# A change to a kernel

A Trainium2 kernel in raw Bass. Each change is traced through the code before it is run; then its result is given, and at the end why.

## The inputs

From the reference program:

~~~python
D_MODEL = 1024
BATCH = 1
SEQ = 256
DEPTH = 1
MEM_LEN = 256
NSA_HEAD_DIM = 64
NSA_WIDTH = D_MODEL // 2
NSA_HEADS = NSA_WIDTH // NSA_HEAD_DIM
NSA_KV_GROUPS = 2
NSA_Q_PER_KV = NSA_HEADS // NSA_KV_GROUPS
CMP_BLOCK = 32
CMP_STRIDE = 16
CMP_HIDDEN = 2 * NSA_HEAD_DIM
SLC_BLOCK = 64
SLC_TOPN = 16
SLC_QBLOCK = 64
WIN = 512
WIN_QBLOCK = 128
FORCE_SCORE = 1e4
HG_DK = 128
HG_DV = HG_DK
HG_HEADS = (D_MODEL - NSA_WIDTH) // HG_DK
HG_CHUNK = 64
XA_HEADS = 4
XA_HEAD_DIM = D_MODEL // XA_HEADS
PEER_HEADS = 8
PEER_NKEYS = 128
PEER_N_EXPERTS = PEER_NKEYS * PEER_NKEYS
PEER_DKEY = 128
PEER_TOPK = 16
PEER_TOKEN_BLOCK = 128
IN_SPLITS = (NSA_WIDTH,) + (NSA_KV_GROUPS * NSA_HEAD_DIM,) * 6 + (NSA_HEADS * 3,) + (HG_HEADS * HG_DK, HG_HEADS * HG_DK, HG_HEADS * HG_DV, HG_HEADS * HG_DV)
IN_COLS = sum(IN_SPLITS)
LN_EPS = 1e-5
NEG_INF = -1e30
DEEPNORM_ALPHA = (2.0 * DEPTH) ** 0.25
DEEPNORM_BETA = (8.0 * DEPTH) ** -0.25
_drawn_inputs = setup_inputs
def setup_inputs(seed: int = 0) -> dict:
    key = jax.random.key(seed)
    ks = jax.random.split(key, 18)
    def nrm(k, shape, scale):
        return jax.random.normal(k, shape, jnp.float32) * scale
    D = D_MODEL
    return {
        'x': nrm(ks[0], (BATCH, SEQ, D), 1.0),
        'mem': nrm(ks[1], (BATCH, MEM_LEN, D), 1.0),
        'w_in': nrm(ks[2], (DEPTH, D, IN_COLS), D ** -0.5),
        'cmp_pos': nrm(ks[3], (DEPTH, 2, CMP_BLOCK, NSA_HEAD_DIM), 0.1),
        'cmp_w1': nrm(ks[4], (DEPTH, 2, CMP_BLOCK * NSA_HEAD_DIM, CMP_HIDDEN), (CMP_BLOCK * NSA_HEAD_DIM) ** -0.5),
        'cmp_w2': nrm(ks[5], (DEPTH, 2, CMP_HIDDEN, NSA_HEAD_DIM), CMP_HIDDEN ** -0.5),
        'hgrn_lb_logits': nrm(ks[6], (DEPTH + 1, HG_HEADS, HG_DK), 0.5),
        'hgrn_norm_w': 1.0 + nrm(ks[7], (DEPTH, HG_HEADS, HG_DV), 0.02),
        'w_out': nrm(ks[8], (DEPTH, D, D), D ** -0.5 * DEEPNORM_BETA),
        'xa_wq': nrm(ks[9], (DEPTH, D, D), D ** -0.5),
        'xa_wkv': nrm(ks[10], (DEPTH, D, 2 * D), D ** -0.5),
        'xa_wo': nrm(ks[11], (DEPTH, D, D), D ** -0.5 * DEEPNORM_BETA),
        'peer_wq': nrm(ks[12], (DEPTH, D, PEER_HEADS * PEER_DKEY), D ** -0.5),
        'peer_subkeys': nrm(ks[13], (DEPTH, PEER_HEADS, 2, PEER_NKEYS, PEER_DKEY // 2), (PEER_DKEY // 2) ** -0.5),
        'peer_down': nrm(ks[14], (DEPTH, PEER_N_EXPERTS, D), D ** -0.5),
        'peer_up': nrm(ks[15], (DEPTH, PEER_N_EXPERTS, D), DEEPNORM_BETA),
        'ln_g': 1.0 + nrm(ks[16], (DEPTH, 3, D), 0.02),
        'ln_b': nrm(ks[17], (DEPTH, 3, D), 0.02),
    }
def setup_inputs(seed=0):
    import zlib
    import numpy as np
    out = dict(_drawn_inputs(seed))
    spreads = {}
    factors = {'hgrn_norm_w': 3.239}
    for name, (base, spread) in spreads.items():
        noise = np.random.default_rng([zlib.crc32(name.encode()), seed]).standard_normal(out[name].shape)
        drawn = base * np.exp(spread * noise) if base else spread * noise
        out[name] = jnp.asarray(drawn.astype(out[name].dtype))
    for name, factor in factors.items():
        out[name] = (out[name] * factor).astype(out[name].dtype)
    return out
~~~

## The kernel

This version passes the check below. Parts that the changes do not touch are left out, as marked.

~~~python
import numpy as np
import concourse.bass as bass
import concourse.mybir as mybir
FP32 = mybir.dt.float32
F32R = mybir.dt.float32r
BF16 = mybir.dt.bfloat16
F16 = mybir.dt.float16
U32 = mybir.dt.uint32
U16 = mybir.dt.uint16
ACT = mybir.ActivationFunctionType
ALU = mybir.AluOpType
AX = mybir.AxisListType
P = 128
D = 1024
S = 256
NT = S // P
KD = D // P
HD = 64
NH = 8
G = 2
REP = NH // G
CB, CS = 32, 16
NC = (S - CB) // CS + 1
HH = 4
XH = 4
PH = 8
TOPK = 16
NK = 128
E_TILES = NK * NK // P
ALPHA = 2.0 ** 0.25
EPS = 1e-5
VG = 2 * P + 3 * NH
RUNS = [("kc", "T", 0, 1), ("vc", "T", 0, 1), ("ks", "T", 0, 1), ("kw", "T", 0, 1), ("q", "T", 0, 4),
# ... lines 34 to 36 left out
CROSS_TILES = [(0, 0), (1, 0), (0, 2), (0, 4), (0, 6), (1, 2), (1, 4), (1, 6)]
JOINT = 3
def plan():
    tiles, at, use = [], {}, 0
    for name, kind, i0, count in RUNS:
# ... lines 42 to 55 left out
                    m = min(per, KD - k)
                    tiles.append((name, kind, i, k, m, cols, k == 0, k + m == KD, use))
                    k += m
                use += NT
    return tiles, at, use
TILES, AT, USES = plan()
N1 = len(TILES)
DEPTH = 4
EARLY = 8
LAST = 4
RING = 5
GATE_SCALE = 2.0 ** 15
HALF = E_TILES // 2
TOK = 8
GROUPS = S // TOK
VECTOR_READS = ("wo", "xo")
def consumers():
    count, out = [0, 0], []
    for name, kind, i, k0, m, cols, first, last, use in TILES:
        if first:
            v = int(name in VECTOR_READS)
            for _ in range(1 if kind == "T" else NT):
                count[v] += 1
                out.append((v, count[v]))
    return out, count
TAKEN, TAKEN_ALL = consumers()
def banks():
    where = []
    for name, kind, i, k0, m, cols, first, last, use in TILES:
        if first:
            for t in range(1 if kind == "T" else NT):
                home = {("wo", 0): 2, ("wo", 1): 4, ("xo", 1): 4}.get((name, i))
                where.append((use + t) % 2 if home is None else home + t)
    before = [max((v for v in range(u) if where[v] == where[u]), default=None) for u in range(len(where))]
    return where, before
BANK, BEFORE = banks()
FIRST_HALVES = [n for n, (name, *_, last, use) in enumerate(TILES) if name in VECTOR_READS and last]
UNITS = []
for pair in range(REP // 2):
    UNITS += [(b, pair, t) for b in range(2) for t in range(NT)] + [(2, pair, 0)]
XU = len(UNITS)
# ... lines 97 to 99 left out
    def gemm(k):
        nonlocal n
        for _ in range(k):
            out.append(("gemm", n))
            if AT["hf"] <= n < AT["hf"] + HH:
                out.append(("decay", n - AT["hf"]))
            n += 1
    def bare(k):
        nonlocal n
        for _ in range(k):
            out.append(("bare", n))
            if AT["hf"] <= n < AT["hf"] + HH:
                out.append(("decay", n - AT["hf"]))
            n += 1
# ... lines 114 to 184 left out
ORDER = order()
DOWN, UP = N1, N1 + E_TILES
ALL = N1 + 2 * E_TILES
POOL_FROM, POOL_TO = N1 - 4, N1 + 24
DECODE = 8
def slot(n):
    return n % EARLY if n < N1 else (n - N1 + N1 % EARLY) % RING
def slots():
    held, count, before, arrived = {}, [0] * EARLY, [], []
    for n in range(ALL):
        q = slot(n)
        before.append(held.get(q))
        held[q] = n
        count[q] += 16 if n else 0
        arrived.append(count[q])
    return before, arrived
SLOT_BEFORE, ARRIVED = slots()
def table_order():
    out = []
    g = 0
    for j in range(E_TILES):
        out.append(("down", j))
        if j == 30:
# ... lines 208 to 227 left out
TABLE_ORDER = table_order()
class Steps:
    def __init__(self, engine, semaphore):
        self.engine, self.semaphore, self.count = engine, semaphore, 0
    def __call__(self, instruction):
        instruction.then_inc(self.semaphore, 1)
        self.count += 1
        return self.count
    def wait(self, count=None):
        self.engine.wait_ge(self.semaphore, self.count if count is None else count)
def build(nc, a):
    from contextlib import ExitStack
    ctx = ExitStack()
    with ctx:
        base = -(-nc.sbuf_base // 32) * 32
        place = {"at": base}
        def sb(name, shape, dt=FP32, at=None):
            size = int(np.prod(shape[1:])) * {FP32: 4, F32R: 4, BF16: 2, F16: 2, U32: 4}[dt]
            size = -(-size // 32) * 32
            where = place["at"] if at is None else at
            if at is None:
                place["at"] += size
            return nc.alloc_sbuf_tensor_at(name, shape, dt, offset=where)
        def ps(name, shape, dt=FP32):
            return ctx.enter_context(nc.psum_tensor(name, shape, dt))
        def sem(name):
            return ctx.enter_context(nc.semaphore(name))
        ident = sb("ident", [P, P])
        identb = sb("identb", [P, P], BF16)
# ... lines 257 to 260 left out
        hi = [sb(f"hi{i}", [P, D], F32R) for i in range(DEPTH)]
        raw, lo = [], []
        def raw_slot(i):
            at = place["at"]
            raw.append(sb(f"raw{i}", [P, D]))
            lo.append(sb(f"lo{i}", [P, D], F32R, at=at))
# ... lines 267 to 269 left out
        H = sb("H", [P, E_TILES, S])
# ... lines 271 to 339 left out
        x1 = sb("x1", [P, NT, D], at=w1_at)
        w2 = sb("w2", [P, 2, HD])
        pos = sb("pos", [P, 2, CB // 2])
        hx = sb("hx", [P, 2 * G * NC])
        hy = sb("hy", [P, 2 * G * NC])
        hz = sb("hz", [P, 2 * G * NC])
        kcmp = sb("kcmp", [P, NC])
        vcmp = sb("vcmp", [NC, P])
        probs = sb("probs", [P, 4 * S])
        probsT = sb("probsT", [P, 4 * S])
        neg_max = sb("neg_max", [P, 2, NH])
        row_max = sb("row_max", [P, NH])
        row_sum = sb("row_sum", [P, 2, NH])
        coef = sb("coef", [P, G * NT * 2])
        cmp_s = sb("cmp_s", [P, G * NT * 2, NC])
        p_hi = sb("p_hi", [P, 2, S], F32R)
        p_lo = sb("p_lo", [P, 2, S], F32R)
        causal = sb("causal", [P, P], BF16)
        cmp_mask = sb("cmp_mask", [P, NT * 2, NC])
# ... lines 359 to 362 left out
        QF = sb("QF", [P, HH, S])
        KB = sb("KB", [P, HH, S])
# ... lines 365 to 374 left out
        mv = sb("mv", [P, NT, 2])
# ... lines 376 to 384 left out
        psG = [ps(f"psG{i}", [P, 512]) for i in range(2)]
        psS = ps("psS", [P, 1024])
        psT = ps("psT", [P, 1024])
        psO = ps("psO", [P, 1024])
        psM = psO[:, 512:1024]
        bank = (psG[0][:], psG[1][:], psO[:, 0:512], psO[:, 512:1024], psS[:, 0:512], psS[:, 512:1024])
        raw_in = [sem(f"raw_in{i}") for i in range(EARLY)]
        hi_done, lo_done, lo_pool, tile_used = sem("hi_done"), sem("lo_done"), sem("lo_pool"), sem("tile_used")
        x_in = [sem(f"x_in{i}") for i in range(4)]
        first_in = [sem(f"first_in{i}") for i in range(2)]
        first_hi, first_lo = sem("first_hi"), sem("first_lo")
        mem_in, const_in, comp_in = sem("mem_in"), sem("const_in"), sem("comp_in")
        rec_in, xtok_in, subk_in, ln_in = sem("rec_in"), sem("xtok_in"), sem("subk_in"), sem("ln_in")
        shift_in, out_done = sem("shift_in"), sem("out_done")
        mask_in, w1_in, norm_in = sem("mask_in"), sem("w1_in"), sem("norm_in")
        split_hi, split_lo = sem("split_hi"), sem("split_lo")
        act_took, dve_took = sem("act_took"), sem("dve_took")
        took = (act_took, dve_took)
        blocks_ready, hidden_done, parts_ready, hidden_out, tanh_done, gelu_ready = (
# ... lines 404 to 421 left out
        cross_hi, cross_lo = sem("cross_hi"), sem("cross_lo")
# ... lines 423 to 432 left out
        def unit(u):
            b, pair, t = UNITS[u]
            return b, pair, t, REP if b < 2 else G * NT * 2, P * (t + 1) if b < 2 else NC
        TURNED = (1, 2, 4, 6, 8, 10)
        def pair_of(p):
            return (p_hi[:], p_lo[:]) if p == 0 else (o_hi[:, 2:4, :], o_lo[:, 2:4, :])
        def later_half(columns, L):
            return columns.rearrange("p (n b l) -> p n b l", b=2, l=L)[:, :, 1, :]
        def cross_half(h):
            return slice(h % 2 * 512, h % 2 * 512 + 512)
        @block.sync
        def _(sp):
            for i in range(4):
                part = slice(2 * i, 2 * i + 2)
                sp.dma_start(xT[:, part, :], a["xT"][:, part, :]).then_inc(x_in[i], 16)
                if i % 2 == 0:
                    half = slice(i * D // 4, (i + 2) * D // 4)
                    sp.dma_start(raw[0][:, half], a["w_stream"][0][:, half]).then_inc(first_in[i // 2], 16)
            for n in range(1, ALL):
                if SLOT_BEFORE[n] is not None:
                    sp.wait_ge(tile_used, SLOT_BEFORE[n] + 1)
                src = a["w_stream"][n] if n < DOWN else a["down"][n - DOWN] if n < UP else a["up"][n - UP]
                sp.dma_start(raw[slot(n)][:], src).then_inc(raw_in[slot(n)], 16)
                if 3 <= n < 7:
                    kv, part = (n - 3) // 2, slice((n - 3) % 2 * CB // 4, ((n - 3) % 2 + 1) * CB // 4)
                    sp.dma_start(w1[:, kv, part, :], a["w1"][:, kv, part, :]).then_inc(w1_in, 16)
                if n == 16:
                    sp.dma_start(memT[:], a["memT"]).then_inc(mem_in, 16)
            for t in range(NT):
                for c, ready in ((0, half_ready), (1, norm_ready)):
                    cols = slice(c * 512, (c + 1) * 512)
                    sp.wait_ge(ready, 2 * NT + t + 1)
                    sp.dma_start(a["out"][t * P:(t + 1) * P, cols], x2[:, t, cols]).then_inc(out_done, 16)
            sp.wait_ge(out_done, 16 * 2 * NT)
        @block.gpsimd
        def _(pool):
# ... lines 469 to 473 left out
            for dst, name in ((pos, "pos"), (w2, "w2")):
                pool.dma_start(dst[:], a[name]).then_inc(comp_in, 16)
            pool.wait_ge(act_took, 2)
            for g in range(G):
                for par in range(2):
# ... lines 479 to 492 left out
            for n in range(POOL_FROM, POOL_TO):
                pool.wait_ge(hi_done, n + 1)
                pool.tensor_tensor(lo[slot(n)][:], raw[slot(n)][:], hi[n % DEPTH][:].bitcast(FP32), ALU.subtract)\
                    .then_inc(lo_pool, 1)
# ... lines 497 to 500 left out
        def _(act):
            def split(n):
                act.wait_ge(raw_in[slot(n)], ARRIVED[n])
                if n >= DEPTH:
                    act.wait_ge(tile_used, n - DEPTH + 1)
                act.activation(hi[n % DEPTH][:], raw[slot(n)][:], ACT.Copy).then_inc(hi_done, 1)
            def take(n):
                name, kind, i, k0, m, cols, first, last, use = TILES[n]
# ... lines 509 to 511 left out
                if kind == "T":
                    src = psG[use % 2][:, 0:S]
                    if name == "hf":
                        act.activation(Fa[:, i * S:(i + 1) * S], src, ACT.Tanh, scale=0.5).then_inc(act_took, 1)
                        return
                    if name == "pq" and i == 0:
                        act.wait_ge(cross_turned, XH)
                    dst = {"kc": kvc[:, 0, :], "vc": kvc[:, 1, :], "ks": kT[0][:], "kw": kT[1][:],
                           "q": qT[:, i % REP, :], "hq": hq[:, i % HH, :], "mk": xk[:, i, :], "xq": xq[:, i, :],
                           "pq": qryT[:, i, :]}[name]
                    act.activation(dst, src, ACT.Copy).then_inc(act_took, 1)
                    return
                for t in range(NT):
# ... lines 525 to 527 left out
                    if name == "vg":
                        act.activation(vg[:, t, 0:2 * P], src[:, 0:2 * P], ACT.Copy)
                        act.activation(vg[:, t, 2 * P:VG], src[:, 2 * P:VG], ACT.Tanh, scale=0.5).then_inc(act_took, 1)
                    elif name == "hv":
                        act.activation(hv[:, t, :], src, ACT.Copy).then_inc(act_took, 1)
                    elif name == "hg":
                        act.activation(hg[:, t, :], src, ACT.Copy)
                        act.activation(hg_t[:, t, :], src, ACT.Tanh, scale=0.5).then_inc(act_took, 1)
                    else:
                        act.activation(xv[:, t, i * 512:(i + 1) * 512], src, ACT.Copy).then_inc(act_took, 1)
            def exp_unit(u):
                b, g, t, heads, keys = unit(u)
# ... lines 540 to 551 left out
            def take_probsT(u):
                b, g, t, heads, keys = unit(u)
                act.wait_ge(turned, u + 1)
                if u:
                    act.wait_ge(pv_done, u)
                if b == 2:
                    act.activation(probsT[0:NC, 0:heads * P], psT[0:NC, 0:heads * P], ACT.Copy).then_inc(probsT_ready, 1)
                else:
                    w = heads * P * (keys // P)
                    act.activation(probsT[:, 0:w], psT[:, 0:w], ACT.Copy).then_inc(probsT_ready, 1)
            def cross_exps(h):
                act.wait_ge(cross_max, h + 1)
                if h >= 2:
                    act.wait_ge(cross_turned, h - 1)
                else:
                    act.wait_ge(turned, XU)
                for t in range(NT):
                    at = h % 2 * 512 + t * S
                    last = act.activation(probs[:, at:at + S], psS[:, at:at + S], ACT.Exp,
                                          bias=neg_max[:, h % 2, t:t + 1], scale=(D // XH) ** -0.5,
                                          accum_out=row_sum[:, h % 2, t:t + 1])
                last.then_inc(cross_exp, 1)
            def cross_take(h):
                act.wait_ge(cross_turned, h + 1)
                if h >= 2:
                    act.wait_ge(cross_valued, h - 1)
                else:
                    act.wait_ge(pv_done, XU)
                act.activation(probsT[:, cross_half(h)], psT[:, 0:512], ACT.Copy).then_inc(cross_probsT, 1)
            for i in range(4):
                part = slice(2 * i, 2 * i + 2)
                act.wait_ge(x_in[i], 16)
                act.activation(o_hi[:, part, :], xT[:, part, :], ACT.Copy).then_inc(split_hi, 1)
                if i % 2 == 0:
                    half = slice(i * D // 4, (i + 2) * D // 4)
                    act.wait_ge(first_in[i // 2], 16)
                    act.activation(hi[0][:, half], raw[0][:, half], ACT.Copy)\
                        .then_inc((first_hi, hi_done)[i // 2], 1)
            for n in range(1, DEPTH):
                split(n)
            for what, i in ORDER:
                if what in ("gemm", "bare"):
                    take(i)
                    split(i + DEPTH)
                    if i == AT["hv"]:
                        act.wait_ge(mem_in, 16)
                        act.activation(b_hi[:], memT[:], ACT.Copy).then_inc(split_hi, 1)
                elif what == "blocks":
                    act.wait_ge(lb_max, 1)
                    act.activation(lb[:, 2:4, :], lb[:, 2:4, :], ACT.Exp).then_inc(lb_exp, 1)
                elif what == "hidden":
                    act.wait_ge(hidden_done, 1)
                    act.activation(parts[:], psM[:, 0:P], ACT.Copy).then_inc(parts_ready, 1)
                elif what == "gelu":
                    act.wait_ge(hidden_done, 2)
                    act.activation(hx[:], psM[:, P:P + 2 * G * NC], ACT.Copy).then_inc(hidden_out, 1)
                    act.wait_ge(hidden_out, 2)
                    act.activation(hy[:], hy[:], ACT.Tanh, scale=(2 / np.pi) ** 0.5).then_inc(tanh_done, 1)
                elif what == "compressed":
                    act.wait_ge(cmp_done, 1)
                    act.activation(kcmp[:], psM[:, 192:192 + NC], ACT.Copy)
                    act.activation(vcmp[:], psM[0:NC, 256:256 + P], ACT.Copy).then_inc(cmp_out, 1)
                elif what == "scores":
                    exp_unit(i)
# ... lines 616 to 627 left out
                elif what == "cross_values":
                    act.wait_ge(cross_valued, i + 1)
                    act.activation(b_hi[:, 2 * i:2 * i + 2, :], psO[:, cross_half(i)].rearrange("p (k c) -> p k c", c=S),
                                   ACT.Copy).then_inc(cross_hi, 1)
                elif what == "level" and i[0] == 8:
                    act.wait_ge(level_done, 17)
                    act.activation(att_off[:], psM, ACT.Copy).then_inc(off_ready, 1)
                elif what == "read_out":
                    act.wait_ge(read_done, i + 1)
                    act.activation(oh[:, i, :], psO[:, i * 512:(i + 1) * 512], ACT.Copy).then_inc(read_out_ready, 1)
                elif what == "route":
                    for u in range(i * NT, (i + 1) * NT):
# ... lines 640 to 646 left out
                elif what == "norm":
                    w, t = i
                    act.wait_ge(var_ready, 3 + w * NT + t)
                    act.activation(std[:, t, 0:1], mv[:, t, 1:2], ACT.Sqrt).then_inc(std_ready, 1)
                elif what == "turn":
                    t = i % 2
                    dst = o_hi if i < 4 else b_hi
                    for b in range(2) if i >= 2 else (1,):
                        act.wait_ge(turn_done, TURNED[i] + (b - 1 if i >= 2 else 0))
                        act.activation(dst[:, 4 * b:4 * b + 4, t * P:(t + 1) * P],
                                       (psO if i in (2, 4) else (psS, psT)[t])[:, b * 512:(b + 1) * 512].rearrange("p (k c) -> p k c", c=P),
                                       ACT.Copy).then_inc(turn_hi, 1)
            act.wait_ge(const_in, 16 * 5)
            act.activation(warm[:], ident[:, 0:8], ACT.Gelu)
            for what, j in TABLE_ORDER:
                if what == "down":
                    act.wait_ge(tile_used, DOWN + j + 1)
                    act.activation(H[:, j, :], psG[j % 2][:, 0:S], ACT.Gelu).then_inc(h_out, 1)
                    split(DOWN + j + DEPTH)
                elif what == "softmax":
                    act.wait_ge(shifted, 1)
                    act.activation(chosen_s[:], chosen_s[:], ACT.Exp).then_inc(gate_exp, 1)
                elif what == "index":
                    act.wait_ge(index_done, 3)
                    act.activation(g_hi[:], psO[:, 2 * S:3 * S], ACT.Copy, scale=GATE_SCALE).then_inc(index_out, 1)
                    for q in range(3):
                        act.activation((i1T, i2T, gT)[q][:], psO[:, q * S:(q + 1) * S], ACT.Copy,
# ... lines 674 to 688 left out
        def _(dve):
            step = Steps(dve, dve_step)
            def rest(n):
                if POOL_FROM <= n < POOL_TO or n >= ALL:
                    return
                dve.wait_ge(hi_done, n + 1)
                dve.tensor_tensor(lo[slot(n)][:], raw[slot(n)][:], hi[n % DEPTH][:].bitcast(FP32), ALU.subtract)\
                    .then_inc(lo_done, 1)
# ... lines 697 to 714 left out
            def variance(t, st, m, eps=EPS):
                dve.bn_aggr(m[:, t, :], st[:, t, :, :].rearrange("p c s -> p (c s)")).then_inc(dve_step, 1)
                step.count += 1
                step.wait()
                dve.tensor_scalar(m[:, t, 1:2], m[:, t, 1:2], eps, None, ALU.add).then_inc(var_ready, 1)
            def normalize(w, t, z, m, sd, rs, gb):
                dve.wait_ge(ln_in, 32 * (w + 1))
                for half, ready in ((slice(0, D // 2), half_ready), (slice(D // 2, D), norm_ready)):
                    step(dve.scalar_tensor_tensor(out=z[:, half], in0=z[:, half], scalar=m[:, t, 0:1], in1=gb[:, 0, half],
                                                  op0=ALU.subtract, op1=ALU.mult))
                    if ready is half_ready:
                        dve.wait_ge(std_ready, 3 + w * NT + t)
                        step(dve.reciprocal(rs[:, t, 0:1], sd[:, t, 0:1]))
                    step.wait()
                    dve.scalar_tensor_tensor(out=z[:, half], in0=z[:, half], scalar=rs[:, t, 0:1], in1=gb[:, 1, half],
                                             op0=ALU.mult, op1=ALU.add).then_inc(ready, 1)
            def max_unit(u):
                b, g, t, heads, keys = unit(u)
                dve.wait_ge(s_done, u + 1)
                if b == 2:
# ... lines 735 to 743 left out
                    dve.tensor_tensor(cmp_s[:], cmp_s[:], row_max[:].unsqueeze(2).broadcast_to([P, heads, NC]),
                                      ALU.subtract).then_inc(max_done, 1)
                    return
                step(dve.tensor_reduce(row_max[:, 0:heads],
# ... lines 748 to 751 left out
            def cross_maxima(h):
                dve.wait_ge(cross_scored, h + 1)
                step(dve.tensor_reduce(row_max[:, 0:NT], psS[:, cross_half(h)].rearrange("p (t n) -> p t n", n=S),
                                       AX.X, ALU.max))
                step.wait()
                dve.tensor_scalar(neg_max[:, h % 2, 0:NT], row_max[:, 0:NT], -(D // XH) ** -0.5, None, ALU.mult)\
                    .then_inc(cross_max, 1)
            def cross_weigh(h):
                dve.wait_ge(cross_exp, h + 1)
                step(dve.reciprocal(coef[:, 0:NT], row_sum[:, h % 2, 0:NT]))
                step.wait()
                both = probs[:, cross_half(h)].rearrange("p (t n) -> p t n", n=S)
                dve.tensor_tensor(both, both, coef[:, 0:NT].unsqueeze(2).broadcast_to([P, NT, S]), ALU.mult)\
                    .then_inc(cross_weighed, 1)
# ... lines 766 to 790 left out
            def gather(p):
                dve.wait_ge(pair_hi, p + 1)
                high, low = pair_of(p)
                dve.tensor_tensor(low, psO[:, 0:512].rearrange("p (j n) -> p j n", n=S), high.bitcast(FP32), ALU.subtract)\
                    .then_inc(pair_lo, 1)
            def lower_bound():
# ... lines 797 to 799 left out
                dve.tensor_tensor(lb[:, 2:4, :], lb[:, 0:2, :], lb[:, 4, :].unsqueeze(1).broadcast_to([P, 2, HH]),
                                  ALU.subtract).then_inc(lb_max, 1)
                dve.wait_ge(lb_exp, 1)
                step(dve.tensor_tensor(lb[:, 4, :], lb[:, 2, :], lb[:, 3, :], ALU.add))
                step.wait()
                step(dve.reciprocal(lb[:, 5, :], lb[:, 4, :]))
                step.wait()
                step(dve.tensor_tensor(lb[:, 6, :], lb[:, 2, :], lb[:, 5, :], ALU.mult))
                step.wait()
                step(dve.tensor_scalar(lb[:, 5, :], lb[:, 6, :], -0.5, 0.5, ALU.mult, ALU.add))
                step.wait()
                step(dve.tensor_tensor(lb[:, 7, :], lb[:, 6, :], lb[:, 5, :], ALU.add))
                step.wait()
            for i in range(4):
                part = slice(2 * i, 2 * i + 2)
                dve.wait_ge(split_hi, i + 1)
                dve.tensor_tensor(o_lo[:, part, :], xT[:, part, :], o_hi[:, part, :].bitcast(FP32), ALU.subtract)\
                    .then_inc(split_lo, 1)
                if i % 2 == 0:
                    half = slice(i * D // 4, (i + 2) * D // 4)
                    dve.wait_ge((first_hi, hi_done)[i // 2], 1)
                    dve.tensor_tensor(lo[0][:, half], raw[0][:, half], hi[0][:, half].bitcast(FP32), ALU.subtract)\
                        .then_inc((first_lo, lo_done)[i // 2], 1)
            for n in range(1, DEPTH):
                rest(n)
            LOWEST = -3.0e38
            def route(h):
                lists = [(t, c) for t in range(NT) for c in range(2)]
                score = {(t, c): route_s[:, t * PH + h, c * NK:(c + 1) * NK] for t, c in lists}
                found, taken = {}, {}
                dve.wait_ge(score_out, NT * (h + 1))
                for t, c in lists:
                    found[t, c] = step(dve.max(unit_m[:, t, c, 0:8], score[t, c]))
                for t, c in lists:
                    step.wait(found[t, c])
                    taken[t, c] = step(dve.match_replace(unit_w[:, t, c, :], unit_m[:, t, c, 0:8], score[t, c], LOWEST))
                for t, c in lists:
                    step(dve.max_index(ranked_i[:, t * PH + h, c, 0:8], unit_m[:, t, c, 0:8], score[t, c]))
                for t, c in lists:
                    step.wait(taken[t, c])
                    found[t, c] = step(dve.max(unit_m[:, t, c, 8:16], unit_w[:, t, c, :]))
                for t, c in lists:
                    step.wait(found[t, c])
                    step(dve.max_index(ranked_i[:, t * PH + h, c, 8:16], unit_m[:, t, c, 8:16], unit_w[:, t, c, :]))
                summed = [step(dve.tensor_tensor(unit_c[:, t], unit_m[:, t, 0, :].unsqueeze(2).broadcast_to([P, TOPK, TOPK]),
                                                 unit_m[:, t, 1, :].unsqueeze(1).broadcast_to([P, TOPK, TOPK]), ALU.add))
                          for t in range(NT)]
                cand = [unit_c[:, t].rearrange("p a b -> p (a b)") for t in range(NT)]
                best = [chosen_s[:, t * PH + h, :] for t in range(NT)]
                at = [picked_p[:, (t * PH + h) * TOPK:(t * PH + h + 1) * TOPK] for t in range(NT)]
                for t in range(NT):
                    step.wait(summed[t])
                    found[t] = step(dve.max(best[t][:, 0:8], cand[t]))
                for t in range(NT):
                    step.wait(found[t])
                    taken[t] = step(dve.match_replace(unit_v[:, t, :], best[t][:, 0:8], cand[t], LOWEST))
                for t in range(NT):
                    step(dve.max_index(at[t][:, 0:8], best[t][:, 0:8], cand[t]))
                for t in range(NT):
                    step.wait(taken[t])
                    found[t] = step(dve.max(best[t][:, 8:16], unit_v[:, t, :]))
                for t in range(NT):
                    step.wait(found[t])
                    step(dve.max_index(at[t][:, 8:16], best[t][:, 8:16], unit_v[:, t, :]))
            for what, i in ORDER:
                if what == "gemm":
# ... lines 866 to 868 left out
                    if i == AT["hq"]:
                        dve.wait_ge(act_took, TAKEN[TILES[AT["vg"]][8] + 1][1])
                        step(dve.tensor_scalar(gate[:], vg[:, :, 2 * P:VG], 1.0, 0.5, ALU.add, ALU.mult))
                elif what == "blocks":
# ... lines 873 to 911 left out
                elif what == "silu":
                    dve.wait_ge(norm_in, 16)
                    dve.wait_ge(act_took, TAKEN[TILES[AT["hg"]][8] + i][1])
                    step(dve.scalar_tensor_tensor(out=hg[:, i, :], in0=hg_t[:, i, :], scalar=1.0, in1=hg[:, i, :],
                                                  op0=ALU.add, op1=ALU.mult))
# ... lines 917 to 941 left out
                elif what == "level" and i[0] < 8:
# ... lines 943 to 956 left out
                    else:
                        L = 1 << (j - 1)
# ... lines 959 to 964 left out
                    if t == 1 and j >= 1:
                        L = 1 << (j - 1)
# ... lines 967 to 1044 left out
            def gate_weights():
                dve.wait_ge(gate_exp, 1)
                step(dve.tensor_reduce(gate_z[:], chosen_s[:], AX.X, ALU.add))
                step.wait()
                step(dve.reciprocal(gate_z[:], gate_z[:]))
                step.wait()
                dve.tensor_tensor(chosen_s[:], chosen_s[:], gate_z[:].unsqueeze(2).broadcast_to([P, PH * NT, TOPK]),
                                  ALU.mult).then_inc(gate_ready, 1)
# ... lines 1053 to 1058 left out
                def pairs(x, n):
                    return x[:, t0:t0 + TOK].rearrange("p (k b) -> p k b", b=2).unsqueeze(2)\
                        .broadcast_to([P, TOK // 2, n, 2])
                def columns(c0, n):
                    return iota[:, c0:c0 + n, :].unsqueeze(1).broadcast_to([P, TOK // 2, n, 2])
# ... lines 1064 to 1068 left out
            def apply_gates(g):
                half, t0, s = g // GROUPS, g % GROUPS * TOK, g % 2
                if g % GROUPS == 0:
                    dve.wait_ge(h_out, (half + 1) * HALF)
                dve.wait_ge(gates_done, g + 1)
                h = H[:, half * HALF:(half + 1) * HALF, t0:t0 + TOK]
                dve.tensor_tensor(h, psO[:, s * 512:(s + 1) * 512].rearrange("p (k j) -> p j k", k=TOK), h, ALU.mult)\
                    .then_inc(gated, 1)
# ... lines 1077 to 1114 left out
        def _(pe):
            def three(out, hi_l, lo_l, hi_r, lo_r, start, stop):
                pe.matmul(out, hi_l, hi_r, start=start, stop=False)
                pe.matmul(out, hi_l, lo_r, start=False, stop=False)
                return pe.matmul(out, lo_l, hi_r, start=False, stop=stop)
            def lo_wait(n):
                if POOL_FROM <= n < POOL_TO:
                    pe.wait_ge(lo_pool, n - POOL_FROM + 1)
                else:
                    pe.wait_ge(lo_done, n + 1 if n < POOL_FROM else n + 1 - (POOL_TO - POOL_FROM))
            def gemm(n):
                name, kind, i, k0, m, cols, first, last, use = TILES[n]
                act_hi_t, act_lo_t = (b_hi, b_lo) if name in ("mk", "mv", "xo", "pq") else (o_hi, o_lo)
                if n:
                    lo_wait(n)
                if name == "mk" and i == 0:
                    pe.wait_ge(split_lo, 5)
                turned_in = 0
                if name == "wo" and i == 0 and k0 < 4:
                    pe.wait_ge(pair_lo, k0 // 2 + 1)
                if name in ("xq", "pq") and i == 0 or name == "wo" and (i, k0) == (0, 4):
                    turned_in = TURNED[2 * ("wo", "xq", "pq").index(name) + 1]
                if name == "xo" and i == 0:
                    pe.wait_ge(cross_lo, k0 // 2 + 1)
                if first:
                    for u in range(use, use + (1 if kind == "T" else NT)):
                        if BEFORE[u] is not None:
                            v, count = TAKEN[BEFORE[u]]
                            pe.wait_ge(took[v], count)
                    if BANK[use] == 2:
                        pe.wait_ge(read_out_ready, NT)
                    if BANK[use] == 4:
                        if name == "wo":
                            pe.wait_ge(turn_lo, TURNED[1])
                        else:
                            pe.wait_ge(cross_exp, XH)
                s = n % DEPTH
                if kind == "T":
                    wh = hi[s][:].rearrange("p (k c) -> p k c", c=P)
                    wl = lo[slot(n)][:].rearrange("p (k c) -> p k c", c=P)
                    for k in range(KD):
                        if turned_in and k % 4 == 0:
                            pe.wait_ge(turn_lo, turned_in - 1 + k // 4)
                        if n == 0 and k % 4 == 0:
                            pe.wait_ge((first_lo, lo_done)[k // 4], 1)
                        if n == 0 and k % 2 == 0:
                            pe.wait_ge(split_lo, k // 2 + 1)
                        mm = three(psG[use % 2][:, 0:S], wh[:, k, :], wl[:, k, :], act_hi_t[:, k, :],
                                   act_lo_t[:, k, :], k == 0, k == KD - 1)
                else:
                    for t in range(NT):
                        if turned_in:
                            pe.wait_ge(turn_lo, t + 1)
                        for kk in range(m):
                            cut = slice(kk * cols, (kk + 1) * cols)
                            k = k0 + kk
                            left_hi, left_lo = (p_hi, p_lo) if name == "wo" and k < 2 else (act_hi_t, act_lo_t)
                            mm = three(bank[BANK[use + t]][:, 0:cols], left_hi[:, k, t * P:(t + 1) * P],
                                       left_lo[:, k, t * P:(t + 1) * P], hi[s][:, cut], lo[slot(n)][:, cut],
                                       k == 0, k == KD - 1)
                        if t == 0 and n in FIRST_HALVES:
                            mm.then_inc(first_half, 1)
                mm.then_inc(tile_used, 1)
# ... lines 1178 to 1193 left out
            def scores(u):
                b, g, t, heads, keys = unit(u)
                if u == 0:
                    pe.wait_ge(const_in, 16 * 5)
                    pe.wait_ge(act_took, TAKEN[TILES[AT["vg"]][8] + 1][1])
                if b == 2:
                    pe.wait_ge(cmp_out, 1)
# ... lines 1201 to 1257 left out
            def cross_scores(h):
                pe.wait_ge(act_took, TAKEN[TILES[AT["xq"] + 2 * h + 1][8]][1])
                if h >= 2:
                    pe.wait_ge(cross_exp, h - 1)
                else:
                    pe.wait_ge(turn_lo, TURNED[3])
                for t in range(NT):
                    at = h % 2 * 512 + t * S
                    for kk in range(2):
                        mm = pe.matmul(psS[:, at:at + S], xq[:, 2 * h + kk, t * P:(t + 1) * P],
                                       xk[:, 2 * h + kk, :], start=kk == 0, stop=kk == 1)
                mm.then_inc(cross_scored, 1)
            def cross_probs(h):
                pe.wait_ge(cross_weighed, h + 1)
                if h:
                    pe.wait_ge(cross_probsT, h)
                for t in range(NT):
                    for kb in range(2):
                        mm = pe.transpose(psT[:, (t * 2 + kb) * P:(t * 2 + kb + 1) * P],
                                          probs[:, h % 2 * 512 + t * S + kb * P:h % 2 * 512 + t * S + (kb + 1) * P],
                                          ident[:])
                mm.then_inc(cross_turned, 1)
            def cross_values(h):
                pe.wait_ge(cross_probsT, h + 1)
                if h >= 2:
                    pe.wait_ge(cross_lo, h - 1)
                turned_probs = probsT[:, cross_half(h)].rearrange("p (t k n) -> p t k n", t=NT, k=2)
                for d in range(2):
                    at = h % 2 * 512 + d * S
                    for kb in range(2):
                        mm = pe.matmul(psO[:, at:at + S].rearrange("p (t n) -> p t n", t=NT),
                                       xv[:, kb, (2 * h + d) * P:(2 * h + d + 1) * P], turned_probs[:, :, kb, :],
                                       start=kb == 0, stop=kb == 1)
                mm.then_inc(cross_valued, 1)
            for what, i in ORDER:
                if what in ("gemm", "bare"):
                    gemm(i)
                elif what == "joint":
                    joint(i)
                elif what == "hidden":
                    pe.wait_ge(blocks_ready, 1)
                    pe.wait_ge(w1_in, 16 * 4)
                    for m in range(CB // 4):
                        for q in range(4):
# ... lines 1302 to 1330 left out
                elif what == "level":
# ... lines 1332 to 1339 left out
                    for h in range(HH):
# ... lines 1341 to 1349 left out
                        else:
                            L = 1 << (j - 1)
# ... lines 1352 to 1367 left out
                elif what == "route":
                    if i == 0:
                        pe.wait_ge(subk_in, 48)
                        pe.wait_ge(cross_lo, XH)
                    pe.wait_ge(act_took, TAKEN[TILES[AT["pq"] + i][8]][1])
                    for u in range(i * NT, (i + 1) * NT):
                        if u >= 4:
# ... lines 1375 to 1379 left out
                elif what == "turn":
                    t = i % 2
                    if i < 2:
                        pe.wait_ge(rec_ready, i + 1)
                    if i == 0:
                        pe.wait_ge(exp_done, XU)
                        pe.wait_ge(probsT_ready, XU)
                    elif i in (2, 3):
                        pe.wait_ge(half_ready, i - 1)
                        pe.wait_ge(turn_lo, TURNED[i - 2])
                    elif i in (4, 5):
                        pe.wait_ge(half_ready, i - 1)
                        pe.wait_ge(cross_lo, XH)
                    for k in range(KD) if i >= 2 else range(KD // 2, KD):
                        if i >= 2 and k == KD // 2:
                            pe.wait_ge(norm_ready, i - 1)
                        if i < 2:
                            src = oh[:, t, k % 4 * P:(k % 4 + 1) * P]
                        else:
                            src = (x1, x2)[i // 2 - 1][:, t, k * P:(k + 1) * P]
                        mm = pe.transpose((psO if i in (2, 4) else (psS, psT)[t])[:, k * P:(k + 1) * P], src, ident[:])
                        if k % 4 == 3:
                            mm.then_inc(turn_done, 1)
            def down(j):
                n = DOWN + j
                lo_wait(n)
                if j >= 2:
                    pe.wait_ge(h_out, j - 1)
                wh = hi[n % DEPTH][:].rearrange("p (k c) -> p k c", c=P)
                wl = lo[slot(n)][:].rearrange("p (k c) -> p k c", c=P)
                for k in range(KD):
                    mm = three(psG[j % 2][:, 0:S], wh[:, k, :], wl[:, k, :], b_hi[:, k, :], b_lo[:, k, :],
                               k == 0, k == KD - 1)
                mm.then_inc(tile_used, 1)
            def gates(g):
                s = g % 2
                pe.wait_ge(one_ready, g + 1)
                if g == 0:
                    pe.wait_ge(index_out, 4)
                if g >= 2:
                    pe.wait_ge(gated, g - 1)
                out = psO[:, s * 512:(s + 1) * 512].rearrange("p (k j) -> p k j", k=TOK)
                for k in range(TOK):
                    pe.matmul(out[:, k, :], one2[s][:, k // 2, :, k % 2], one1_hi[s][:, k // 2, :, k % 2], start=True, stop=False)
                    mm = pe.matmul(out[:, k, :], one2[s][:, k // 2, :, k % 2], one1_lo[s][:, k // 2, :, k % 2], start=False, stop=True)
                mm.then_inc(gates_done, 1)
# ... lines 1426 to 1472 left out
def tile_of(w):
    return w.reshape(KD, P, P).transpose(1, 0, 2).reshape(P, D)
# ... lines 1475 to 1478 left out
    wo = np.concatenate([w_out[:512].reshape(G, REP, HD, D).transpose(1, 0, 2, 3).reshape(512, D), w_out[512:]])
# ... lines 1480 to 1483 left out
    for n, (name, kind, i, k0, m, cols, first, last, use) in enumerate(TILES):
# ... lines 1485 to 1507 left out
def kernel(x, mem, w_in, cmp_pos, cmp_w1, cmp_w2, hgrn_lb_logits, hgrn_norm_w, w_out,
# ... lines 1509 to 1535 left out
    aps = {k: nc.dram_tensor(f"in_{k}", v.shape, mybir.dt.from_np(v.dtype), kind="ExternalInput").ap()
           for k, v in arrays.items()}
    aps["out"] = nc.dram_tensor("out_x", (S, D), FP32, kind="ExternalOutput").ap()
# ... lines 1539 to 1542 left out
~~~

## The check

Each version is built for the chip and then run in the instruction-level simulator with its race detector on. The run must end, and the outputs must be finite and agree with the reference within bounds. A version can fail by a data race, a semaphore race, a deadlock, NaN or inf, wrong values, a read of memory that it has not written, or a refusal by the build. The simulator fills memory that was never written with NaN and refuses most reads of bytes that still belong to an earlier tile.

## Change 1, to the kernel above

~~~diff
--- before.py
+++ after.py
@@ -62,6 +62,7 @@
 N1 = len(TILES)
 DEPTH = 4
 EARLY = 8
+FIRST, WARM = 2, 28
 LAST = 4
 RING = 5
 GATE_SCALE = 2.0 ** 15
@@ -195,7 +196,7 @@
         q = slot(n)
         before.append(held.get(q))
         held[q] = n
-        count[q] += 16 if n else 0
+        count[q] += 16 if n >= FIRST else 0
         arrived.append(count[q])
     return before, arrived
 SLOT_BEFORE, ARRIVED = slots()
@@ -346,6 +347,7 @@
         kcmp = sb("kcmp", [P, NC])
         vcmp = sb("vcmp", [NC, P])
         probs = sb("probs", [P, 4 * S])
+        warm_in = sb("warm_in", [P, S], BF16, at=place["at"])
         probsT = sb("probsT", [P, 4 * S])
         neg_max = sb("neg_max", [P, 2, NH])
         row_max = sb("row_max", [P, NH])
@@ -391,7 +393,8 @@
         raw_in = [sem(f"raw_in{i}") for i in range(EARLY)]
         hi_done, lo_done, lo_pool, tile_used = sem("hi_done"), sem("lo_done"), sem("lo_pool"), sem("tile_used")
         x_in = [sem(f"x_in{i}") for i in range(4)]
-        first_in = [sem(f"first_in{i}") for i in range(2)]
+        first_in = [sem(f"first_in{i}") for i in range(2 * FIRST)]
+        warm_ready = sem("warm_ready")
         first_hi, first_lo = sem("first_hi"), sem("first_lo")
         mem_in, const_in, comp_in = sem("mem_in"), sem("const_in"), sem("comp_in")
         rec_in, xtok_in, subk_in, ln_in = sem("rec_in"), sem("xtok_in"), sem("subk_in"), sem("ln_in")
@@ -448,7 +451,11 @@
                 if i % 2 == 0:
                     half = slice(i * D // 4, (i + 2) * D // 4)
                     sp.dma_start(raw[0][:, half], a["w_stream"][0][:, half]).then_inc(first_in[i // 2], 16)
-            for n in range(1, ALL):
+            for n in range(1, FIRST):
+                for c in range(2):
+                    half = slice(c * D // 2, (c + 1) * D // 2)
+                    sp.dma_start(raw[n][:, half], a["w_stream"][n][:, half]).then_inc(first_in[2 * n + c], 16)
+            for n in range(FIRST, ALL):
                 if SLOT_BEFORE[n] is not None:
                     sp.wait_ge(tile_used, SLOT_BEFORE[n] + 1)
                 src = a["w_stream"][n] if n < DOWN else a["down"][n - DOWN] if n < UP else a["up"][n - UP]
@@ -587,7 +594,12 @@
                     act.wait_ge(first_in[i // 2], 16)
                     act.activation(hi[0][:, half], raw[0][:, half], ACT.Copy)\
                         .then_inc((first_hi, hi_done)[i // 2], 1)
-            for n in range(1, DEPTH):
+            for n in range(1, FIRST):
+                for c in range(2):
+                    half = slice(c * D // 2, (c + 1) * D // 2)
+                    act.wait_ge(first_in[2 * n + c], 16)
+                    act.activation(hi[n][:, half], raw[n][:, half], ACT.Copy).then_inc((first_hi, hi_done)[c], 1)
+            for n in range(FIRST, DEPTH):
                 split(n)
             for what, i in ORDER:
                 if what in ("gemm", "bare"):
@@ -810,6 +822,7 @@
                 step.wait()
                 step(dve.tensor_tensor(lb[:, 7, :], lb[:, 6, :], lb[:, 5, :], ALU.add))
                 step.wait()
+            dve.memset(warm_in[:], 1.0).then_inc(warm_ready, 1)
             for i in range(4):
                 part = slice(2 * i, 2 * i + 2)
                 dve.wait_ge(split_hi, i + 1)
@@ -820,7 +833,13 @@
                     dve.wait_ge((first_hi, hi_done)[i // 2], 1)
                     dve.tensor_tensor(lo[0][:, half], raw[0][:, half], hi[0][:, half].bitcast(FP32), ALU.subtract)\
                         .then_inc((first_lo, lo_done)[i // 2], 1)
-            for n in range(1, DEPTH):
+            for n in range(1, FIRST):
+                for c in range(2):
+                    half = slice(c * D // 2, (c + 1) * D // 2)
+                    dve.wait_ge((first_hi, hi_done)[c], n + 1)
+                    dve.tensor_tensor(lo[n][:, half], raw[n][:, half], hi[n][:, half].bitcast(FP32), ALU.subtract)\
+                        .then_inc((first_lo, lo_done)[c], 1)
+            for n in range(FIRST, DEPTH):
                 rest(n)
             LOWEST = -3.0e38
             def route(h):
@@ -1122,16 +1141,24 @@
                     pe.wait_ge(lo_pool, n - POOL_FROM + 1)
                 else:
                     pe.wait_ge(lo_done, n + 1 if n < POOL_FROM else n + 1 - (POOL_TO - POOL_FROM))
+            def keep_busy(count):
+                for i in range(count):
+                    pe.matmul(psG[0][:, 0:P], identb[:], identb[:], start=True, stop=True)
             def gemm(n):
                 name, kind, i, k0, m, cols, first, last, use = TILES[n]
                 act_hi_t, act_lo_t = (b_hi, b_lo) if name in ("mk", "mv", "xo", "pq") else (o_hi, o_lo)
-                if n:
+                if n >= FIRST:
                     lo_wait(n)
                 if name == "mk" and i == 0:
                     pe.wait_ge(split_lo, 5)
                 turned_in = 0
                 if name == "wo" and i == 0 and k0 < 4:
                     pe.wait_ge(pair_lo, k0 // 2 + 1)
+                if name == "pq" and i == 0:
+                    keep_busy(12)
+                if name == "wo" and (i, k0) == (0, 4):
+                    pe.wait_ge(act_took, TAKEN[TILES[AT["mv"]][8] + 1][1])
+                    keep_busy(24)
                 if name in ("xq", "pq") and i == 0 or name == "wo" and (i, k0) == (0, 4):
                     turned_in = TURNED[2 * ("wo", "xq", "pq").index(name) + 1]
                 if name == "xo" and i == 0:
@@ -1155,8 +1182,8 @@
                     for k in range(KD):
                         if turned_in and k % 4 == 0:
                             pe.wait_ge(turn_lo, turned_in - 1 + k // 4)
-                        if n == 0 and k % 4 == 0:
-                            pe.wait_ge((first_lo, lo_done)[k // 4], 1)
+                        if n < FIRST and k % 4 == 0:
+                            pe.wait_ge((first_lo, lo_done)[k // 4], n + 1)
                         if n == 0 and k % 2 == 0:
                             pe.wait_ge(split_lo, k // 2 + 1)
                         mm = three(psG[use % 2][:, 0:S], wh[:, k, :], wl[:, k, :], act_hi_t[:, k, :],
@@ -1289,6 +1316,9 @@
                                        xv[:, kb, (2 * h + d) * P:(2 * h + d + 1) * P], turned_probs[:, :, kb, :],
                                        start=kb == 0, stop=kb == 1)
                 mm.then_inc(cross_valued, 1)
+            pe.wait_ge(warm_ready, 1)
+            for i in range(WARM):
+                pe.matmul(psT[:, 0:S], warm_in[:, 0:P], warm_in[:], start=True, stop=True)
             for what, i in ORDER:
                 if what in ("gemm", "bare"):
                     gemm(i)
@@ -1388,10 +1418,14 @@
                         pe.wait_ge(half_ready, i - 1)
                         pe.wait_ge(turn_lo, TURNED[i - 2])
                     elif i in (4, 5):
+                        pe.wait_ge(cross_lo, XH)
+                        if i == 5:
+                            keep_busy(32)
                         pe.wait_ge(half_ready, i - 1)
-                        pe.wait_ge(cross_lo, XH)
                     for k in range(KD) if i >= 2 else range(KD // 2, KD):
                         if i >= 2 and k == KD // 2:
+                            if i == 5:
+                                keep_busy(8)
                             pe.wait_ge(norm_ready, i - 1)
                         if i < 2:
                             src = oh[:, t, k % 4 * P:(k % 4 + 1) * P]
~~~

### Trace

1. The hunks, in the diff's order.
- `FIRST, WARM = 2, 28` adds two constants.
- `slots()` counts 16 only for `n >= FIRST`, which changes `ARRIVED`.
- `warm_in` is bf16 [128, 256] at `place["at"]`, just before `probsT`.
- `first_in` grows to 4 semaphores, and `warm_ready` is new.
- SP loads tile 1 in halves on `first_in[2]` and `first_in[3]`.
- ACT splits tile 1 in halves into `hi[1]`, on `first_hi` and `hi_done`.
- DVE memsets `warm_in` and makes `lo[1]` in halves, on `first_lo` and `lo_done`.
- PE gets `keep_busy` on `psG[0][:, 0:128]`, called before `pq` 0, before `wo` (0,4) and in turn 5. It drops `lo_wait(1)`, takes half waits for tile 1, and runs 28 warm matmuls into `psT[:, 0:256]`.
- Turn 4/5 takes its `cross_lo` wait before `half_ready`.

2. Does `raw_in` still count correctly? Tile 1 no longer signals it, and tile 0 still does not. Slot 1 next holds n=9: `count[1]` goes from 0 to 16, so `split(9)` waits `raw_in[1] >= 16`, and the DMA for 9 is the first to increment it. Slot 2 holds n=2 with 16, then n=10 with 32, as before. SP waits `tile_used >= 2` before loading n=9 over tile 1, and `SLOT_BEFORE` is not changed. Each `first_in[k]` receives one DMA of 16, so no two transfers share one. The late tiles shift consistently, because DMA and count use the same `slot(n)` and the same threshold.

3. Do the half counts match? ACT: tile 0 gives `first_hi`=1 and `hi_done`=1; tile 1 gives 2 and 2; `split(2)` gives `hi_done`=3, which is the `n + 1` that `rest(2)` waits for. DVE for tile 1 waits `first_hi >= 2`, then `hi_done >= 2`, and leaves `first_lo`=2, `lo_done`=2. `rest(2)` makes `lo_done` 3, matching `lo_wait(2)`. PE at n=1 waits `first_lo >= 2` at k=0 and `lo_done >= 2` at k=4. Tile 1 is `vc`, kind T, and its columns 0:512 are k 0..3, so each half is complete before its reader. ACT and DVE queues are strict FIFO, so the increments come in order.

4. `lo[1]` lies on `raw[1]`. Can DVE overwrite raw while ACT still reads it? Half c is overwritten only after the matching `first_hi` or `hi_done` reaches 2, attached to the activation that read that half. The other half is separate bytes. That is ordered.

5. Space and aliasing of `warm_in`. With `at` given, `place["at"]` does not move, so `probsT` starts on the same 512 bytes and nothing grows. The memset writes all 256 columns; PE waits `warm_ready >= 1`, then reads `warm_in[:, 0:P]` and `warm_in[:]`. The next visible writer is `take_probsT(0)`, behind `turned >= 1`, which PE raises after the warm matmuls. Matmuls complete in program order, so the overwrite is ordered. Later reads of `probsT` in the cross part cover what `cross_take` wrote. Whether an unprinted buffer is placed over this region cannot be told.

6. Are the warm matmuls legal? bf16 [128,128] by [128,256] into fp32 uses 1 KiB in one bank, start and stop on each. The first reader of `psT` is ACT after `turned`. PE's own transposes come later in its order, so the 28 results are overwritten or never read. DVE reaches the memset without any PE wait, so no cycle forms.

7. Operands of `keep_busy`: `identb` is bf16 [128,128] in SBUF, output 512 bytes of `psG[0]`. `identb` is among the constants, whose loads are left out; `scores(0)` waits `const_in >= 80` before any of these calls. Each matmul starts afresh and clears the `has_written` bits of the bank, so is a group open in `psG[0]`? At `wo` (0,4) the open groups are in banks 2 and 3, by `home` 2. At turn 5 and `pq` 0, `xo` is finished. The next real group in bank 0 begins with `k == 0` as start, so dummy values cannot remain in it.

8. `keep_busy(12)` in `pq` 0 stands before the `BEFORE` waits, as do the 32 and 8 in turn 5. Can DVE still be reading bank 0? Counts of T tiles are even (kc, vc, ks, kw; four of q, hf, hq; eight of mk, xq) and other column tiles use two each. Thus `xo` i=0 has t=0 in bank 0 and t=1 in bank 1, while `xo` i=1 is in banks 4 and 5. Before turn 5, turn 4 waited `half_ready >= 3`, raised by the normalisation (w=1, t=0) of columns 0:512. That data is built from bank 0's result, and its mean needs the whole row, so DVE's read of bank 0 is finished. All three calls are closed by that wait, although `add_residual` is not printed.

9. `keep_busy(24)` at `wo` (0,4): the last user of bank 0 must have been taken. `take` for `mv` writes `i * 512`, so `mv` has i=0 and i=1, four uses in all; call the first U. The wait is `TAKEN[TILES[AT["mv"]][8] + 1]`. If `AT["mv"]` is the first tile, it covers U and U+1 only, and the read of i=1, t=0 in bank 0 would be left open if that group came before `wo` (0,4). Does anything else order that read?

10. `gemm(n)` waits for `lo_done` of n, which DVE raises only behind `hi_done` of n, and ACT issues `split(n)` after `take(n-4)`. With L the last `mv` tile before `wo` and `wo` (0,4) = L+3, this proves only `take(L-1)`, not `take(L)`. Other waits passed by then are `read_out_ready >= NT` at `wo` (0,0), `pair_lo >= 2` at `wo` (0,2), and `exp_done`, `probsT_ready` >= 10 in turn 0. Each comes through ACT's FIFO queue, so each closes the read if the last `mv` gemm stands before that ACT step in `ORDER`. As `mv` needs only `mem`, it is plausible filler among the ten units and levels, before the pairs and the read-out.

11. `RUNS`, `plan` and `order` are partly left out, so neither the meaning of `AT["mv"]` nor the place of the last `mv` gemm is settled. Runs carry a start index, so `mv` may be two runs, with `AT` naming either. This stays an open point, pointing to a PE write against an ACT read in one bank if it fails.

12. Deadlock at that wait? ACT's take of the `mv` group that this wait counts needs nothing of `wo` (0,4): it waits for `tile_used` from tiles already issued and for `silu_ready` from earlier DVE steps. In turn 4/5 both waits stay and only their order changes; neither producer depends on these transposes. No cycle.

13. Weighing. Counters, halves, aliasing and the `psT` warm-up are ordered by printed lines. The riskiest access is `keep_busy(24)` into `psG[0]`; its own wait may cover only half of `mv`. The forecast is a pass, with a bank conflict as the main alternative.

Verdict before the run: it passes the check (chance of passing: 75 in 100).

### Result

The version passed the check. It also gave the right result on a Trainium2 chip.

## Why change 1 passed

A near version read memory that it had not written, or went out of bounds:

~~~text
RuntimeError: Attempt to read data for sbuf tensor warm_in_143 (id: 100) accessed memory that's potentially conflicting with
  - probsT_144 (line 251, 
~~~

From that version to this one:

~~~diff
--- before.py
+++ after.py
@@ -1144,5 +1144,5 @@
             def keep_busy(count):
                 for i in range(count):
-                    pe.matmul(psG[0][:, 0:S], warm_in[:, 0:P], warm_in[:], start=True, stop=True)
+                    pe.matmul(psG[0][:, 0:P], identb[:], identb[:], start=True, stop=True)
             def gemm(n):
                 name, kind, i, k0, m, cols, first, last, use = TILES[n]
@@ -1156,8 +1156,8 @@
                     pe.wait_ge(pair_lo, k0 // 2 + 1)
                 if name == "pq" and i == 0:
-                    keep_busy(6)
+                    keep_busy(12)
                 if name == "wo" and (i, k0) == (0, 4):
                     pe.wait_ge(act_took, TAKEN[TILES[AT["mv"]][8] + 1][1])
-                    keep_busy(16)
+                    keep_busy(24)
                 if name in ("xq", "pq") and i == 0 or name == "wo" and (i, k0) == (0, 4):
                     turned_in = TURNED[2 * ("wo", "xq", "pq").index(name) + 1]
@@ -1419,13 +1419,13 @@
                         pe.wait_ge(turn_lo, TURNED[i - 2])
                     elif i in (4, 5):
-                        pe.wait_ge(half_ready, i - 1)
                         pe.wait_ge(cross_lo, XH)
                         if i == 5:
-                            keep_busy(4)
+                            keep_busy(32)
+                        pe.wait_ge(half_ready, i - 1)
                     for k in range(KD) if i >= 2 else range(KD // 2, KD):
                         if i >= 2 and k == KD // 2:
+                            if i == 5:
+                                keep_busy(8)
                             pe.wait_ge(norm_ready, i - 1)
-                            if i == 4:
-                                keep_busy(16)
                         if i < 2:
                             src = oh[:, t, k % 4 * P:(k % 4 + 1) * P]
~~~

The most fragile point is the second life of the bytes under `warm_in`. It is placed with `at=place["at"]`, which does not advance the allocator, so `probsT` starts on the same 512 bytes per partition. The only reads of `warm_in` are the 28 matmuls before the `ORDER` loop. They follow `pe.wait_ge(warm_ready, 1)` and come before `take_probsT(0)`, which waits for `turned`, a signal that PE raises later.

The late calls use `pe.matmul(psG[0][:, 0:P], identb[:], identb[:], ...)`. `identb` has its own allocation, so these reads do not touch the `probsT` bytes.

The near version read `warm_in` in `keep_busy`, whose calls come only after `probsT` was filled. Its message names exactly that: reading `warm_in_143` meets memory "potentially conflicting with" `probsT_144`. The deciding rule is the simulator's, from the message: most reads, a matmul's among them, of bytes taken over by a later tensor are refused under the earlier name until they are written again under it. The message does not say which call it was; likely the one before `wo` (0,4), the earliest.

The other risk is PE writing `psG[0]` while another engine still reads it: ACT for `mv`, DVE for `xo`. The `act_took` wait before `keep_busy(24)`, and for the later calls turn 4's `half_ready >= 3`, stand against it; the clean race check agrees.

The trace in hindsight. Step 5 (the overlay and its early reads) with step 7 (`identb` as the late operand) decided the case, though neither said that a late read of `warm_in` would be refused. Recounted: `raw_in[1]` reaches 16 at n=9; `hi_done` and `lo_done` reach 3 after tile 2; `XU` is 2 × 5 = 10; `half_ready` 3 is w=1, t=0.

Steps 8 to 11 rest on left-out `plan`, `order` and `RUNS`: the even use numbers, `wo` (0,4) as L+3, and which `mv` group `AT["mv"]` names. The pass settles that no conflict in bank 0 was found on this build, not which wait covers the last `mv` take. It also shows that no unprinted overlay on the bytes of step 5 led to a report in this run.

To carry over. When a scratch operand is overlaid on a later tensor's bytes, list every read of it, including those inside helpers called late. Each must come before the later tensor's first write, unless the scratch operand is written again before the read; a helper called after that is served, as here, by an operand with its own bytes.
